# A change to a kernel

A Trainium2 kernel in Tile for eight cores. Each change is traced through the code before it is run; then its result is given, and at the end why.

## The inputs

From the reference program:

~~~python
D_MODEL = 1024
BATCH = 1
SEQ = 1024
DEPTH = 1
CHUNK = 64
Q_BLOCK = 128
SPARSE_Q_BLOCK = 64
D_MIX = D_MODEL
A_HEADS = 4
A_QK_DIM = 64
A_V_DIM = 2 * A_QK_DIM
A_WIDTH = A_HEADS * A_V_DIM
A_QK_WIDTH = A_HEADS * 2 * A_QK_DIM
B_HEADS = 8
B_HEAD_DIM = 64
B_WIDTH = B_HEADS * B_HEAD_DIM
IDX_HEADS = 4
IDX_DIM = 64
TOPK_MAX = 256
N_BUCKETS = 32
MAX_DISTANCE = 128
N_BIAS_HEADS = A_HEADS + B_HEADS
EPS = 1e-6
SPLIT_SIZES = (A_QK_WIDTH, A_QK_WIDTH, A_WIDTH, A_WIDTH,
               B_WIDTH, B_WIDTH, B_WIDTH, B_WIDTH,
               IDX_HEADS * IDX_DIM, IDX_DIM, IDX_HEADS)
D_IN_PROJ = sum(SPLIT_SIZES)
kernel_name = "hybrid_diffattn_dsa_streaming_block"
_drawn_inputs = setup_float32
def setup_float32(seed: int = 0) -> dict:
    key = jax.random.key(0)
    ks = jax.random.split(key, 12)
    f32 = jnp.float32
    x = jax.random.normal(ks[0], (BATCH, SEQ, D_MODEL), f32)
    norm_w = 1.0 + 0.01 * jax.random.normal(ks[1], (DEPTH, D_MODEL), f32)
    w_in = jax.random.normal(ks[2], (DEPTH, D_MODEL, D_IN_PROJ), f32) * D_MODEL ** -0.5
    w_out = jax.random.normal(ks[3], (DEPTH, D_MIX, D_MODEL), f32) * D_MIX ** -0.5
    lambda_q1 = 0.1 * jax.random.normal(ks[4], (DEPTH, A_QK_DIM), f32)
    lambda_k1 = 0.1 * jax.random.normal(ks[5], (DEPTH, A_QK_DIM), f32)
    lambda_q2 = 0.1 * jax.random.normal(ks[6], (DEPTH, A_QK_DIM), f32)
    lambda_k2 = 0.1 * jax.random.normal(ks[7], (DEPTH, A_QK_DIM), f32)
    subln_w = 1.0 + 0.01 * jax.random.normal(ks[8], (DEPTH, A_V_DIM), f32)
    rel_bias = 0.5 * jax.random.normal(ks[9], (N_BUCKETS, N_BIAS_HEADS), f32)
    final_norm_w = 1.0 + 0.01 * jax.random.normal(ks[10], (D_MODEL,), f32)
    return {"x": x, "norm_w": norm_w, "w_in": w_in, "w_out": w_out,
            "lambda_q1": lambda_q1, "lambda_k1": lambda_k1,
            "lambda_q2": lambda_q2, "lambda_k2": lambda_k2,
            "subln_w": subln_w, "rel_bias": rel_bias, "final_norm_w": final_norm_w}
def setup_float32(seed=0):
    import zlib
    import numpy as np
    out = dict(_drawn_inputs(seed))
    spreads = {}
    factors = {'norm_w': 6.452,
     'lambda_k1': 5.597,
     'lambda_q2': 5.953,
     'subln_w': 8.0,
     'final_norm_w': 5.843}
    for name, (base, spread) in spreads.items():
        noise = np.random.default_rng([zlib.crc32(name.encode()), seed]).standard_normal(out[name].shape)
        drawn = base * np.exp(spread * noise) if base else spread * noise
        out[name] = __import__('jax').numpy.asarray(drawn.astype(out[name].dtype))
    for name, factor in factors.items():
        out[name] = (out[name] * factor).astype(out[name].dtype)
    return out
def setup_inputs():
    return {k: jnp.asarray(v).astype(jnp.bfloat16) for k, v in setup_float32(0).items()}
~~~

## The kernel

This version passes the check below.

~~~python
import numpy as np
import ml_dtypes
import concourse.bass as bass
from concourse import mybir
F32 = mybir.dt.float32
F16 = mybir.dt.float16
BF = mybir.dt.bfloat16
ACT = mybir.ActivationFunctionType
ALU = mybir.AluOpType
AX = mybir.AxisListType
GROUPS = [list(range(8))]
BUCKET_STEPS = [(-90, 14), (-63, 13), (-45, 12), (-31, 11), (-22, 10), (-15, 9), (-11, 8), (-7, 7), (-6, 6),
                (-5, 5), (-4, 4), (-3, 3), (-2, 2), (-1, 1), (0, 0), (1, 17), (2, 18), (3, 19), (4, 20), (5, 21),
                (6, 22), (7, 23), (8, 24), (12, 25), (16, 26), (23, 27), (32, 28), (46, 29), (64, 30), (91, 31)]
NEG = -60000.0
OFF = dict(aq=0, ak=512, av=1024, ag=1536, bq=2048, bk=2560, bv=3072, bg=3584, idx=4096)
ROUNDS = 7
Z0 = 0.45
OUTER = 33.0
def input_shard_spec():
    return {}
def _bucket_onehot():
    rel = np.arange(-255, 129)
    b = np.full(rel.shape, 15)
    for start, v in BUCKET_STEPS:
        b[rel >= start] = v
    e = np.zeros((32, rel.size), np.float32)
    e[b, np.arange(rel.size)] += 1.0
    e[15, :] -= 1.0
    return e.astype(ml_dtypes.bfloat16)
def _norm_ppf(q):
    from statistics import NormalDist
    return NormalDist().inv_cdf(q)
def _row_table():
    tab = np.zeros((8, 128, 4), np.float32)
    for c in range(8):
        for p in range(128):
            ext = c * 128 + 64 + (64 if p >= 64 else 0)
            q = 1.0 - 256.0 / ext if ext > 256 else 0.02
            tab[c, p] = (ext, 1.0 / ext, _norm_ppf(min(max(q, 0.02), 0.98)) - Z0, 0.0)
    return tab
def kernel(tc, ins, outs):
    nc = tc.nc
    V, S, G, T, D = nc.vector, nc.scalar, nc.gpsimd, nc.tensor, nc.sync
    x, w_in, w_out = ins["x"], ins["w_in"], ins["w_out"]
    out = outs[0]
    eye = np.eye(128, dtype=np.float32)
    c_idf = nc.inline_tensor(eye, "c_idf")
    c_idb = nc.inline_tensor(eye.astype(ml_dtypes.bfloat16), "c_idb")
    c_idh = nc.inline_tensor(np.concatenate([eye, eye[::-1]], 1).astype(np.float16), "c_idh")
    c_oneh = nc.inline_tensor(_bucket_onehot(), "c_oneh")
    c_row = nc.inline_tensor(_row_table(), "c_row")
    c_iota = nc.inline_tensor(np.broadcast_to(np.arange(1024, dtype=np.float16), (128, 1024)).copy(), "c_iota")
    bias_dram = nc.dram_tensor("bias_scratch", [12, 384], F16)
    pid_s = nc.sync.partition_id()
    pid_g = nc.gpsimd.partition_id()
    xr = x[0].rearrange("(t p) d -> t p d", p=128)
    wv = w_in[0].rearrange("(k p) e -> p k e", p=128)
    with tc.sbuf_pool(name="per", bufs=1) as per, tc.sbuf_pool(name="wk", bufs=2) as wk, \
            tc.sbuf_pool(name="sm", bufs=4) as sm, \
            tc.psum_pool(name="ps", bufs=2) as ps, tc.psum_pool(name="pt", bufs=2) as pt, \
            tc.psum_pool(name="po", bufs=2) as po:
        def P(shape, dt, name, tag=None):
            return per.tile(shape, dt, name=name, tag=tag or name)
        idb = P([128, 128], BF, "idb")
        D.dma_start(out=idb[:], in_=c_idb[:, :])
        nw = P([128, 8], BF, "nw")
        D.dma_start(out=nw[:], in_=ins["norm_w"][0].rearrange("(k p) -> p k", p=128))
        wkw = P([128, 8, 68], BF, "wkw")
        D.dma_start(out=wkw[:], in_=wv[:, :, 4352:4420])
        xin = P([128, 8, 1024], BF, "xin", "g_xin")
        for t in range(4):
            D.dma_start(out=xin[:, t, :], in_=xr[t])
        wqi = P([128, 8, 256], BF, "wqi", "g_wqi")
        D.dma_start(out=wqi[:], in_=wv[:, :, 4096:4352])
        xown = P([128, 1024], BF, "xown")
        D.dma_start(out=xown[:], in_=x[0][bass.ds(pid_s * 128, 128), :])
        for t in range(4, 8):
            D.dma_start(out=xin[:, t, :], in_=xr[t])
        idf = P([128, 128], F32, "idf")
        D.dma_start(out=idf[:], in_=c_idf[:, :])
        rowt = P([128, 4], F32, "rowt")
        D.dma_start(out=rowt[:], in_=c_row[bass.ds(pid_s, 1), :, :].rearrange("o p f -> (o p) f"))
        iota = P([128, 1024], F16, "iota")
        D.dma_start(out=iota[:], in_=c_iota[:, :])
        oneh = P([32, 384], BF, "oneh")
        D.dma_start(out=oneh[:], in_=c_oneh[:, :])
        relb = P([32, 12], BF, "relb")
        D.dma_start(out=relb[:], in_=ins["rel_bias"][:, :])
        wraw = P([128, 8, 576], BF, "wraw", "g_wraw")
        for dst, n, off in ((0, 64, pid_s * 64 + OFF["bk"]), (64, 64, pid_s * 64 + OFF["ak"]),
                            (128, 64, pid_s * 64 + OFF["bq"]), (192, 64, pid_s * 64 + OFF["aq"]),
                            (256, 128, (pid_s // 2) * 128 + OFF["av"]), (384, 64, pid_s * 64 + OFF["bv"]),
                            (448, 64, pid_s * 64 + OFF["ag"]), (512, 64, pid_s * 64 + OFF["bg"])):
            D.dma_start(out=wraw[:, :, dst:dst + n], in_=wv[:, :, bass.ds(off, n)])
        idhx = P([128, 256], F16, "idhx")
        D.dma_start(out=idhx[:], in_=c_idh[:, :])
        idh, exh = idhx[:, 0:128], idhx[:, 128:256]
        lamt = P([128, 4, 64], BF, "lamt")
        for i, nme in enumerate(("lambda_q1", "lambda_k1", "lambda_q2", "lambda_k2")):
            D.dma_start(out=lamt[:, i, :], in_=ins[nme][0].partition_broadcast(128))
        subw = P([128, 128], BF, "subw")
        D.dma_start(out=subw[:], in_=ins["subln_w"][0].partition_broadcast(128))
        fnw = P([128, 1024], BF, "fnw")
        D.dma_start(out=fnw[:], in_=ins["final_norm_w"][:].partition_broadcast(128))
        ones = P([128, 128], F32, "ones")
        G.memset(ones[:], 1.0)
        mhalf = P([128, 8], F32, "mhalf")
        G.memset(mhalf[:], -0.5)
        half = P([128, 1], F32, "half")
        G.memset(half[:], 0.5)
        nwf = P([128, 8], F32, "nwf")
        V.tensor_copy(out=nwf[:], in_=nw[:])
        w32 = P([128, 8, 64], F32, "w32", "g_w32")
        wkhl = P([128, 8, 128], BF, "wkhl", "g_wk")
        V.tensor_tensor(out=w32[:], in0=wkw[:, :, 0:64], in1=nwf[:].unsqueeze(2).to_broadcast([128, 8, 64]), op=ALU.mult)
        V.tensor_copy(out=wkhl[:, :, 0:64], in_=w32[:])
        V.tensor_tensor(out=wkhl[:, :, 64:128], in0=w32[:], in1=wkhl[:, :, 0:64], op=ALU.subtract)
        xT = P([128, 8, 1024], BF, "xT", "g_xT")
        ssq = P([128, 8], F32, "ssq")
        rcol = P([128, 8], F32, "rcol")
        rbc = P([128, 1024], F32, "rbc")
        KA = P([128, 1024], F16, "KA", "g_KA")
        KB = P([128, 1024], F16, "KB", "g_KB")
        QA = P([128, 4, 128], F16, "QA")
        QB = P([128, 4, 128], F16, "QB")
        sc = P([128, 1024], F32, "sc")
        gcol = P([128, 1], F32, "gcol")
        iw = P([128, 4], F32, "iw")
        def transposes(src, dst):
            tp = pt.tile([128, 8, 128], BF, name="tp", tag="t")
            for k in range(8):
                T.transpose(tp[:, k, :], src[:, k * 128:(k + 1) * 128], idb[:])
            return tp
        def xtile(t):
            tp = transposes(xin[:, t, :], None)
            V.tensor_copy(out=xT[:, :, t * 128:(t + 1) * 128], in_=tp[:])
            junk = wk.tile([128, 1024], BF, name="junk")
            S.activation(out=junk[:], in_=xin[:, t, :], func=ACT.Square, accum_out=ssq[:, t:t + 1])
        kps = ps.tile([128, 1024], F32, name="s")
        def ik_mm(n):
            for k in range(8):
                T.matmul(kps[:, n * 512:(n + 1) * 512], lhsT=wkhl[:, k, :], rhs=xT[:, k, n * 512:(n + 1) * 512], start=(k == 0), stop=(k == 7))
        def ik_evac(n):
            sl = slice(n * 512, (n + 1) * 512)
            S.activation(out=KA[:, sl], in_=kps[:, sl], func=ACT.Copy, scale=gcol[:])
            S.activation(out=KB[0:64, sl], in_=kps[0:64, sl], func=ACT.Copy, scale=gcol[0:64])
            V.scalar_tensor_tensor(out=KB[64:128, sl], in0=kps[0:64, sl], scalar=gcol[0:64], in1=KA[0:64, sl], op0=ALU.mult, op1=ALU.subtract)
        def scores(n):
            sl = slice(n * 512, (n + 1) * 512)
            for h in range(4):
                lp = po.tile([128, 512], F32, name="o")
                T.matmul(lp[:], lhsT=QA[:, h, :], rhs=KA[:, sl], start=True, stop=False)
                T.matmul(lp[:], lhsT=QB[:, h, :], rhs=KB[:, sl], start=False, stop=True)
                rl = wk.tile([128, 512], F32, name="rl", bufs=3)
                S.activation(out=rl[:], in_=lp[:], func=ACT.Relu)
                if h == 0:
                    V.tensor_scalar(out=sc[:, sl], in0=rl[:], scalar1=iw[:, 0:1], scalar2=None, op0=ALU.mult)
                else:
                    V.scalar_tensor_tensor(out=sc[:, sl], in0=rl[:], scalar=iw[:, h:h + 1], in1=sc[:, sl], op0=ALU.mult, op1=ALU.add)
        for t in range(4):
            xtile(t)
        ik_mm(0)
        junk = wk.tile([128, 1024], BF, name="junk")
        ssqo = P([128, 1], F32, "ssqo")
        S.activation(out=junk[:], in_=xown[:], func=ACT.Square, accum_out=ssqo[:])
        gp = po.tile([128, 512], F32, name="o")
        T.matmul(gp[:, 0:1], lhsT=ones[:], rhs=ssqo[:], start=True, stop=True)
        gm = P([128, 1], F32, "gm")
        V.tensor_scalar(out=gm[:], in0=gp[:, 0:1], scalar1=1.0 / 131072, scalar2=1e-6, op0=ALU.mult, op1=ALU.add)
        G.tensor_tensor(out=gcol[:], in0=gm[:], in1=mhalf[:, 0:1], op=ALU.pow)
        tpo = transposes(xown[:], None)
        xs32 = P([128, 8, 128], F32, "xs32", "g_low")
        xsh = P([128, 8, 128], BF, "xsh", "g_xsh")
        xsl = P([128, 8, 128], BF, "xsl", "g_xsl")
        V.tensor_tensor(out=xs32[:], in0=tpo[:], in1=nwf[:].unsqueeze(2).to_broadcast([128, 8, 128]), op=ALU.mult)
        V.tensor_copy(out=xsh[:], in_=xs32[:])
        V.tensor_tensor(out=xsl[:], in0=xs32[:], in1=xsh[:], op=ALU.subtract)
        qps = po.tile([128, 512], F32, name="o")
        for pr_ in range(2):
            for g, xs in enumerate((xsh, xsl)):
                for k in range(8):
                    T.matmul(qps[:, pr_ * 128:(pr_ + 1) * 128], lhsT=wqi[:, k, pr_ * 128:(pr_ + 1) * 128], rhs=xs[:, k, :], start=(g == 0 and k == 0), stop=(g == 1 and k == 7))
        wps = po.tile([128, 512], F32, name="o")
        for g, xs in enumerate((xsh, xsl)):
            for k in range(8):
                T.matmul(wps[:, 0:4], lhsT=xs[:, k, :], rhs=wkw[:, k, 64:68], start=(g == 0 and k == 0), stop=(g == 1 and k == 7))
        for s_ in range(2):
            src = qps[s_ * 64:(s_ + 1) * 64, 0:256].rearrange("p (a f) -> p a f", a=2)
            for d in range(2):
                dst = QA[d * 64:(d + 1) * 64, s_::2, :]
                if d == 0:
                    V.tensor_scalar(out=dst, in0=src, scalar1=gcol[s_ * 64:(s_ + 1) * 64], scalar2=None, op0=ALU.mult)
                else:
                    S.activation(out=dst, in_=src, func=ACT.Copy, scale=gcol[s_ * 64:(s_ + 1) * 64])
            V.scalar_tensor_tensor(out=QB[0:64, s_::2, :], in0=src, scalar=gcol[s_ * 64:(s_ + 1) * 64], in1=QA[s_ * 64:(s_ + 1) * 64, s_::2, :], op0=ALU.mult, op1=ALU.subtract)
        G.tensor_copy(out=QB[64:128], in_=QA[64:128])
        V.tensor_copy(out=iw[:], in_=wps[:, 0:4])
        ik_evac(0)
        for t in range(4, 8):
            xtile(t)
        ik_mm(1)
        scores(0)
        ik_evac(1)
        scores(1)
        V.tensor_scalar(out=ssq[:], in0=ssq[:], scalar1=1.0 / 1024, scalar2=1e-6, op0=ALU.mult, op1=ALU.add)
        G.tensor_tensor(out=rcol[:], in0=ssq[:], in1=mhalf[:], op=ALU.pow)
        rhalf = P([128, 8], F32, "rhalf")
        G.tensor_scalar(out=rhalf[:], in0=rcol[:], scalar1=0.5, scalar2=0.0, op0=ALU.mult, op1=ALU.add)
        rps = ps.tile([128, 1024], F32, name="s")
        for t in range(8):
            T.matmul(rps[:, t * 128:(t + 1) * 128], lhsT=rcol[:, t:t + 1].to_broadcast([128, 128]), rhs=idf[:], start=True, stop=True)
        S.copy(out=rbc[:], in_=rps[:])
        alw = P([128, 1024], F32, "alw", "g_alw")
        V.tensor_scalar(out=alw[:], in0=iota[:], scalar1=rowt[:, 0:1], scalar2=None, op0=ALU.is_lt)
        pen = P([128, 1024], F32, "pen", "g_pen")
        G.tensor_scalar(out=pen[:], in0=alw[:], scalar1=-1.0, scalar2=1e30, op0=ALU.add, op1=ALU.mult)
        rbm = P([128, 1024], F32, "rbm", "g_rbm")
        G.tensor_tensor(out=rbm[:], in0=alw[:], in1=rbc[:], op=ALU.mult)
        s1, s2 = P([128, 1], F32, "s1"), P([128, 1], F32, "s2")
        V.scalar_tensor_tensor(out=sc[:], in0=sc[:], scalar=1.0, in1=rbm[:], op0=ALU.mult, op1=ALU.mult, accum_out=s1[:])
        junk = wk.tile([128, 1024], BF, name="junk")
        S.activation(out=junk[:], in_=sc[:], func=ACT.Square, accum_out=s2[:])
        V.tensor_tensor(out=sc[:], in0=sc[:], in1=pen[:], op=ALU.add)
        mu, sg_ = P([128, 1], F32, "mu"), P([128, 1], F32, "sg_")
        m2 = P([128, 1], F32, "m2")
        V.tensor_scalar(out=mu[:], in0=s1[:], scalar1=rowt[:, 1:2], scalar2=None, op0=ALU.mult)
        V.scalar_tensor_tensor(out=m2[:], in0=mu[:], scalar=mu[:], in1=mu[:], op0=ALU.mult, op1=ALU.bypass)
        V.scalar_tensor_tensor(out=sg_[:], in0=s2[:], scalar=rowt[:, 1:2], in1=m2[:], op0=ALU.mult, op1=ALU.subtract)
        V.tensor_scalar(out=sg_[:], in0=sg_[:], scalar1=1e-30, scalar2=None, op0=ALU.max)
        G.tensor_tensor(out=sg_[:], in0=sg_[:], in1=half[:], op=ALU.pow)
        lo, t1, nt2 = P([128, 1], F32, "lo"), P([128, 1], F32, "t1"), P([128, 1], F32, "nt2")
        w3 = P([128, 1], F32, "w3")
        b1, b2, c1, c2 = (P([128, 1], F32, n_) for n_ in ("b1", "b2", "c1", "c2"))
        cj = P([128, 1024], BF, "cj")
        V.scalar_tensor_tensor(out=t1[:], in0=sg_[:], scalar=rowt[:, 2:3], in1=mu[:], op0=ALU.mult, op1=ALU.add)
        V.scalar_tensor_tensor(out=nt2[:], in0=sg_[:], scalar=-2 * Z0, in1=t1[:], op0=ALU.mult, op1=ALU.subtract)
        V.scalar_tensor_tensor(out=lo[:], in0=sg_[:], scalar=-OUTER, in1=t1[:], op0=ALU.mult, op1=ALU.add)
        def probe():
            V.tensor_scalar(out=cj[:], in0=sc[:], scalar1=t1[:], scalar2=None, op0=ALU.is_ge, op1=ALU.add, accum_out=c1[:])
            jk = wk.tile([128, 1024], BF, name="junk")
            S.activation(out=jk[:], in_=sc[:], func=ACT.Sign, bias=nt2[:], accum_out=c2[:])
        probe()
        d_ = P([128, 1], F32, "d_")
        V.tensor_scalar(out=b1[:], in0=c1[:], scalar1=256.0, scalar2=None, op0=ALU.is_ge)
        V.tensor_scalar(out=b2[:], in0=c2[:], scalar1=-512.0, scalar2=None, op0=ALU.is_ge)
        V.tensor_tensor(out=d_[:], in0=b1[:], in1=b2[:], op=ALU.subtract)
        V.tensor_scalar(out=w3[:], in0=d_[:], scalar1=(2 * Z0 - OUTER) / 3, scalar2=OUTER / 3, op0=ALU.mult, op1=ALU.add)
        V.tensor_tensor(out=w3[:], in0=w3[:], in1=sg_[:], op=ALU.mult)
        V.tensor_scalar(out=b1[:], in0=b1[:], scalar1=OUTER, scalar2=None, op0=ALU.mult)
        V.scalar_tensor_tensor(out=b1[:], in0=b2[:], scalar=2 * Z0, in1=b1[:], op0=ALU.mult, op1=ALU.add)
        V.scalar_tensor_tensor(out=lo[:], in0=b1[:], scalar=sg_[:], in1=lo[:], op0=ALU.mult, op1=ALU.add)
        for r_ in range(ROUNDS):
            V.tensor_tensor(out=t1[:], in0=lo[:], in1=w3[:], op=ALU.add)
            V.scalar_tensor_tensor(out=nt2[:], in0=w3[:], scalar=-1.0, in1=t1[:], op0=ALU.mult, op1=ALU.subtract)
            probe()
            V.tensor_scalar(out=b1[:], in0=c1[:], scalar1=256.0, scalar2=w3[:], op0=ALU.is_ge, op1=ALU.mult)
            V.tensor_scalar(out=b2[:], in0=c2[:], scalar1=-512.0, scalar2=w3[:], op0=ALU.is_ge, op1=ALU.mult)
            V.scalar_tensor_tensor(out=lo[:], in0=b1[:], scalar=b2[:], in1=lo[:], op0=ALU.add, op1=ALU.add)
            if r_ < ROUNDS - 1:
                V.tensor_scalar(out=w3[:], in0=w3[:], scalar1=1.0 / 3, scalar2=None, op0=ALU.mult)
        hi, nhi = P([128, 1], F32, "hi"), P([128, 1], F32, "nhi")
        V.tensor_tensor(out=hi[:], in0=lo[:], in1=w3[:], op=ALU.add)
        V.tensor_scalar(out=nhi[:], in0=hi[:], scalar1=-1.0, scalar2=None, op0=ALU.mult)
        jk = wk.tile([128, 1024], BF, name="junk")
        chi = P([128, 1], F32, "chi")
        S.activation(out=jk[:], in_=sc[:], func=ACT.Sign, bias=nhi[:], accum_out=chi[:])
        low = P([128, 1024], F32, "low", "g_low")
        V.tensor_scalar(out=low[:], in0=sc[:], scalar1=hi[:], scalar2=-2e30, op0=ALU.is_ge, op1=ALU.mult)
        V.tensor_tensor(out=low[:], in0=low[:], in1=sc[:], op=ALU.add)
        m8 = P([128, 8], F32, "m8")
        V.max(out=m8[:], in_=low[:])
        need = P([128, 1], F32, "need")
        V.tensor_scalar(out=need[:], in0=chi[:], scalar1=-0.5, scalar2=-257.0, op0=ALU.mult, op1=ALU.add)
        V.tensor_scalar(out=need[:], in0=need[:], scalar1=7.0, scalar2=None, op0=ALU.min)
        sel8 = P([128, 8], F32, "sel8")
        thr = P([128, 1], F32, "thr")
        V.scalar_tensor_tensor(out=sel8[:], in0=iota[:, 0:8], scalar=need[:], in1=m8[:], op0=ALU.is_equal, op1=ALU.mult, accum_out=thr[:])
        V.tensor_scalar(out=thr[:], in0=thr[:], scalar1=-1e29, scalar2=None, op0=ALU.max)
        eq = P([128, 1024], F16, "eq", "g_xsh")
        V.tensor_scalar(out=eq[:], in0=sc[:], scalar1=thr[:], scalar2=None, op0=ALU.is_equal)
        nthr = P([128, 1], F32, "nthr")
        G.tensor_scalar(out=nthr[:], in0=thr[:], scalar1=-1.0, scalar2=0.0, op0=ALU.mult, op1=ALU.add)
        sgn = P([128, 1024], BF, "sgn", "g_KA")
        S.activation(out=sgn[:], in_=sc[:], func=ACT.Sign, bias=nthr[:])
        cgt = P([128, 1], F32, "cgt")
        V.tensor_scalar(out=sel8[:], in0=m8[:], scalar1=thr[:], scalar2=None, op0=ALU.is_gt, op1=ALU.add, accum_out=cgt[:])
        V.tensor_scalar(out=chi[:], in0=chi[:], scalar1=0.5, scalar2=512.0, op0=ALU.mult, op1=ALU.add)
        V.tensor_tensor(out=cgt[:], in0=cgt[:], in1=chi[:], op=ALU.add)
        run = P([128, 1024], F16, "run", "g_xsl")
        V.tensor_tensor_scan(out=run[:], data0=eq[:], data1=cj[:], initial=cgt[:], op0=ALU.add, op1=ALU.bypass)
        V.tensor_scalar(out=run[:], in0=run[:], scalar1=256.0, scalar2=None, op0=ALU.is_le)
        wsel = P([128, 1024], BF, "wsel", "g_KB")
        V.tensor_tensor(out=wsel[:], in0=run[:], in1=sgn[:], op=ALU.add)
        msk = P([128, 1024], BF, "msk")
        V.tensor_scalar(out=msk[:], in0=wsel[:], scalar1=1.0, scalar2=-NEG, op0=ALU.is_lt, op1=ALU.mult)
        wall = P([128, 8, 576], F16, "wall")
        for k in range(8):
            V.tensor_scalar(out=wall[:, k, :], in0=wraw[:, k, :], scalar1=nwf[:, k:k + 1], scalar2=None, op0=ALU.mult)
        wo = P([128, 8, 1024], BF, "wo", "g_xin")
        D.dma_start(out=wo[:], in_=w_out[0].rearrange("(k p) e -> p k e", p=128))
        qT, kT = P([128, 1024], F16, "qT"), P([128, 1024], F16, "kT")
        for dst, c0, sc_ in ((kT, 0, 1.0), (qT, 128, 0.125)):
            pp = ps.tile([128, 1024], F32, name="s")
            for n in range(2):
                for k in range(8):
                    T.matmul(pp[:, n * 512:(n + 1) * 512], lhsT=wall[:, k, c0:c0 + 128], rhs=xT[:, k, n * 512:(n + 1) * 512], start=(k == 0), stop=(k == 7))
            V.scalar_tensor_tensor(out=dst[:], in0=pp[:], scalar=sc_, in1=rbc[:], op0=ALU.mult, op1=ALU.mult)
        kAll = P([64, 8, 1024], F16, "kAll")
        qAll = P([64, 8, 128], F16, "qAll")
        with tc.collective(replica_groups=GROUPS, shared_outs=[kAll[:], qAll[:]], sems=2) as cc:
            ra, rb = cc.sems
            ia = cc.remote_dma_broadcast_einops(kAll[:], kT[0:64, :], remote_sem=ra, repeat="R p f -> S p R f")
            ib = cc.remote_dma_broadcast_einops(qAll[:], qT[0:64, :].rearrange("p (s f) -> p s f", s=8), remote_sem=rb, rearrange="R p S f -> S p R f")
            cc.wait_inc(ra, ia, acquire=[kAll[:]])
            cc.wait_inc(rb, ib, acquire=[qAll[:]])
        vv = P([128, 8, 128], F16, "vv")
        vB = P([128, 8, 64], F16, "vB")
        gg = P([128, 8, 128], F16, "gg")
        th = P([128, 8, 128], F16, "th")
        for t in range(8):
            pv = po.tile([128, 512], F32, name="o")
            for k in range(8):
                T.matmul(pv[:, 0:320], lhsT=xT[:, k, t * 128:(t + 1) * 128], rhs=wall[:, k, 256:576], start=(k == 0), stop=(k == 7))
            S.activation(out=vv[:, t, :], in_=pv[:, 0:128], func=ACT.Copy, scale=rcol[:, t:t + 1])
            S.activation(out=vB[:, t, :], in_=pv[:, 128:192], func=ACT.Copy, scale=rcol[:, t:t + 1])
            S.activation(out=gg[:, t, :], in_=pv[:, 192:320], func=ACT.Copy, scale=rcol[:, t:t + 1])
            S.activation(out=th[:, t, :], in_=pv[:, 192:320], func=ACT.Tanh, scale=rhalf[:, t:t + 1])
        vAll = P([128, 8, 512], F16, "vAll", "g_wraw")
        with tc.collective(replica_groups=GROUPS, shared_outs=[vAll[:]], sems=1) as cc:
            (ra,) = cc.sems
            ia = cc.remote_dma_broadcast_einops(vAll[:], vB[:].rearrange("p t f -> p (t f)"), remote_sem=ra, repeat="R p f -> S p R f")
            cc.wait_inc(ra, ia, acquire=[vAll[:]])
        sendA = P([128, 8, 256], F16, "sendA", "g_wqi")
        G.tensor_scalar(out=th[:], in0=th[:], scalar1=1.0, scalar2=0.5, op0=ALU.add, op1=ALU.mult)
        G.tensor_tensor(out=sendA[:, :, 128:256], in0=th[:], in1=gg[:], op=ALU.mult)
        pb = po.tile([128, 512], F32, name="o")
        T.matmul(pb[0:12, 0:384], lhsT=relb[:], rhs=oneh[:], start=True, stop=True)
        bsb = P([12, 384], F16, "bsb")
        S.copy(out=bsb[:], in_=pb[0:12, 0:384])
        D.dma_start(out=bias_dram[:, :], in_=bsb[:])
        hank = P([128, 256], F16, "hank")
        src = bias_dram[bass.ds(pid_s // 2, 1), :]
        D.dma_start(out=hank[:], in_=bass.AP(src.tensor, src.offset, [[1, 128], [1, 256]]))
        G.memset(hank[64:128, 192:256], NEG)
        toep = P([128, 8, 256], F16, "toep", "g_pen")
        bd = bias_dram[:, :]
        hankB = P([128, 8, 256], F16, "hankB", "g_low")
        D.dma_start(out=hankB[:], in_=bass.AP(bd.tensor, 4 * 384, [[1, 128], [384, 8], [1, 256]]))
        for u in range(2):
            sp = ps.tile([128, 1024], F32, name="s")
            for n in range(2):
                h0 = u * 4 + n * 2
                T.matmul(sp[:, n * 512:(n + 1) * 512], lhsT=exh, rhs=hankB[:, h0:h0 + 2, :], start=True, stop=True)
            S.copy(out=toep[:, u * 4:(u + 1) * 4, :], in_=sp[:].rearrange("p (a f) -> p a f", a=4))
        lpr = P([128, 2, 64], F32, "lpr")
        G.tensor_tensor(out=lpr[:], in0=lamt[:, 0::2, :], in1=lamt[:, 1::2, :], op=ALU.mult)
        lsum = P([128, 2], F32, "lsum")
        V.tensor_reduce(out=lsum[:], in_=lpr[:], axis=AX.X, op=ALU.add)
        lexp = P([128, 2], F32, "lexp")
        S.activation(out=lexp[:], in_=lsum[:], func=ACT.Exp)
        nlam = P([128, 1], F32, "nlam")
        V.tensor_scalar(out=nlam[:], in0=lexp[:, 1:2], scalar1=lexp[:, 0:1], scalar2=-0.2, op0=ALU.subtract, op1=ALU.add)
        sw = P([128, 128], F32, "sw")
        G.tensor_scalar(out=sw[:], in0=subw[:], scalar1=0.8, scalar2=0.0, op0=ALU.mult, op1=ALU.add)
        for i in range(8):
            w = (i + 1) * 128
            sp = ps.tile([128, 1024], F32, name="s")
            b0 = max(0, (i - 1) * 128)
            for c0 in range(0, w, 512):
                c1 = min(w, c0 + 512)
                a0, a1 = max(b0, c0), min(w, c1)
                T.matmul(sp[:, c0:c1], lhsT=qT[64:128, i * 128:(i + 1) * 128], rhs=kT[64:128, c0:c1], start=True, stop=a1 <= a0)
                if a1 > a0:
                    h0 = a0 - (i - 1) * 128
                    T.matmul(sp[:, a0:a1], lhsT=exh, rhs=hank[:, h0:h0 + a1 - a0], start=False, stop=True)
            nm = sm.tile([128, 1], F32, name="nm")
            V.tensor_reduce(out=nm[:], in_=sp[:, 0:w], axis=AX.X, op=ALU.max, negate=True)
            pr = wk.tile([128, 1024], F16, name="pr")
            su = sm.tile([128, 1], F32, name="su")
            S.activation(out=pr[:, 0:w], in_=sp[:, 0:w], func=ACT.Exp, bias=nm[:], accum_out=su[:])
            rs = sm.tile([128, 1], F32, name="rs")
            V.reciprocal(out=rs[:], in_=su[:])
            tp = pt.tile([128, 8, 128], F16, name="tp", tag="t")
            for j in range(i + 1):
                T.transpose(tp[:, j, :], pr[:, j * 128:(j + 1) * 128], idh)
            pT = wk.tile([128, 8, 128], F16, name="pT")
            S.copy(out=pT[:, 0:i + 1, :], in_=tp[:, 0:i + 1, :])
            op = po.tile([128, 512], F32, name="o")
            for j in range(i + 1):
                T.matmul(op[:, 0:128], lhsT=pT[:, j, :], rhs=vv[:, j, :], start=(j == 0), stop=(j == i))
            S.activation(out=sendA[:, i, 0:128], in_=op[:, 0:128], func=ACT.Copy, scale=rs[:])
        recvA = P([128, 8, 256], F16, "recvA", "g_rbm")
        with tc.collective(replica_groups=GROUPS, shared_outs=[recvA[:]], sems=1) as cc:
            (ra,) = cc.sems
            ia = cc.remote_dma_broadcast_einops(recvA[:], sendA[:], remote_sem=ra, rearrange="R p S f -> S p R f")
            cc.wait_inc(ra, ia, acquire=[recvA[:]])
        sneg = P([128, 8, 1152], F32, "sneg")
        G.memset(sneg[:, :, 0:128], 0.0)
        for h in range(8):
            sp = ps.tile([128, 1024], F32, name="s")
            for n in range(2):
                T.matmul(sp[:, n * 512:(n + 1) * 512], lhsT=qAll[:, h, :], rhs=kAll[:, h, n * 512:(n + 1) * 512], start=True, stop=True)
            S.activation(out=sneg[:, h, 128:1152], in_=sp[:], func=ACT.Copy, scale=-1.0)
            win = sneg[:, h, bass.ds(pid_g * 128, 256)]
            G.tensor_tensor(out=win, in0=win, in1=toep[:, h, :], op=ALU.subtract)
        ad = P([128, 4, 128], F32, "ad", "g_KA")
        V.scalar_tensor_tensor(out=ad[:], in0=recvA[:, 1::2, 0:128], scalar=nlam[:], in1=recvA[:, 0::2, 0:128], op0=ALU.mult, op1=ALU.add)
        asq = P([128, 4, 128], F32, "asq", "g_KB")
        G.tensor_tensor(out=asq[:], in0=ad[:], in1=ad[:], op=ALU.mult)
        ams = P([128, 4], F32, "ams")
        V.tensor_reduce(out=ams[:], in_=asq[:], axis=AX.X, op=ALU.add)
        V.tensor_scalar(out=ams[:], in0=ams[:], scalar1=1.0 / 128, scalar2=1e-6, op0=ALU.mult, op1=ALU.add)
        G.tensor_tensor(out=ams[:], in0=ams[:], in1=mhalf[:, 0:4], op=ALU.pow)
        gs = P([128, 4, 128], F32, "gs", "g_w32")
        for h in range(4):
            G.tensor_tensor(out=gs[:, h, :].rearrange("p (a b) -> p a b", a=2), in0=recvA[:, 2 * h:2 * h + 2, 128:192],
                            in1=sw[:].rearrange("p (a b) -> p a b", a=2), op=ALU.mult)
        mixA = P([128, 4, 128], F16, "mixA")
        for h in range(4):
            V.scalar_tensor_tensor(out=mixA[:, h, :], in0=ad[:, h, :], scalar=ams[:, h:h + 1], in1=gs[:, h, :], op0=ALU.mult, op1=ALU.mult)
        tpm = pt.tile([128, 8, 128], F16, name="tp", tag="t")
        for h in range(4):
            T.transpose(tpm[:, h, :], mixA[:, h, :], idh)
        mT = P([128, 8, 128], F16, "mT", "g_wk")
        S.copy(out=mT[:, 0:4, :], in_=tpm[:, 0:4, :])
        yp = ps.tile([128, 1024], F32, name="s")
        for n in range(2):
            for k in range(4):
                T.matmul(yp[:, n * 512:(n + 1) * 512], lhsT=mT[:, k, :], rhs=wo[:, k, n * 512:(n + 1) * 512], start=(k == 0), stop=False)
        mixB = P([128, 8, 64], F16, "mixB")
        for h in range(8):
            sw_ = sneg[:, h, 128:1152]
            nm = sm.tile([128, 1], F32, name="nm")
            V.tensor_tensor_reduce(out=sw_, in0=sw_, in1=msk[:], scale=1.0, scalar=3.0e38, op0=ALU.add, op1=ALU.min, accum_out=nm[:])
            pr = wk.tile([128, 1024], F16, name="pr")
            su = sm.tile([128, 1], F32, name="su")
            S.activation(out=pr[:], in_=sw_, func=ACT.Exp, bias=nm[:], scale=-1.0, accum_out=su[:])
            rs = sm.tile([128, 1], F32, name="rs")
            V.reciprocal(out=rs[:], in_=su[:])
            tp = pt.tile([128, 8, 128], F16, name="tp", tag="t")
            for j in range(8):
                T.transpose(tp[:, j, :], pr[:, j * 128:(j + 1) * 128], idh)
            pT = wk.tile([128, 8, 128], F16, name="pT")
            (V.tensor_copy if h % 2 else S.copy)(out=pT[:], in_=tp[:])
            op = po.tile([128, 512], F32, name="o")
            for j in range(8):
                T.matmul(op[:, 0:64], lhsT=pT[:, j, :], rhs=vAll[:, h, j * 64:(j + 1) * 64], start=(j == 0), stop=(j == 7))
            V.scalar_tensor_tensor(out=mixB[:, h, :], in0=op[:, 0:64], scalar=rs[:], in1=recvA[:, h, 192:256], op0=ALU.mult, op1=ALU.mult)
        tpm2 = pt.tile([128, 8, 128], F16, name="tp", tag="t")
        for h in range(4):
            T.transpose(tpm2[:, h, :], mixB[:, 2 * h:2 * h + 2, :].rearrange("p a b -> p (a b)"), idh)
        S.copy(out=mT[:, 4:8, :], in_=tpm2[:, 0:4, :])
        for n in range(2):
            for k in range(4, 8):
                T.matmul(yp[:, n * 512:(n + 1) * 512], lhsT=mT[:, k, :], rhs=wo[:, k, n * 512:(n + 1) * 512], start=False, stop=(k == 7))
        y = P([128, 1024], F32, "y", "g_alw")
        V.tensor_tensor(out=y[:], in0=yp[:], in1=xown[:], op=ALU.add)
        junk = wk.tile([128, 1024], BF, name="junk")
        yss = P([128, 1], F32, "yss")
        S.activation(out=junk[:], in_=y[:], func=ACT.Square, accum_out=yss[:])
        V.tensor_scalar(out=yss[:], in0=yss[:], scalar1=1.0 / 1024, scalar2=1e-6, op0=ALU.mult, op1=ALU.add)
        G.tensor_tensor(out=yss[:], in0=yss[:], in1=mhalf[:, 0:1], op=ALU.pow)
        yo = P([128, 1024], BF, "yo", "g_xsh")
        V.scalar_tensor_tensor(out=yo[:], in0=y[:], scalar=yss[:], in1=fnw[:], op0=ALU.mult, op1=ALU.mult)
        fin = P([128, 8, 1024], BF, "fin", "g_xT")
        with tc.collective(replica_groups=GROUPS, shared_outs=[fin[:]], sems=1) as cc:
            (ra,) = cc.sems
            ia = cc.remote_dma_broadcast_einops(fin[:], yo[:], remote_sem=ra, repeat="R p f -> S p R f")
            cc.wait_inc(ra, ia, acquire=[fin[:]])
        D.dma_start(out=out[0].rearrange("(r p) d -> p r d", p=128), in_=fin[:])
~~~

## The check

Each version is built for the chip and then run in the instruction-level simulator with its race detector on. The run must end, and the outputs must be finite and agree with the reference within bounds. A version can fail by a data race, a semaphore race, a deadlock, NaN or inf, wrong values, a read of memory that it has not written, or a refusal by the build. The simulator fills memory that was never written with NaN and refuses most reads of bytes that still belong to an earlier tile. Tile gives a tile its slot at its first write; tiles of one tag take their slots in the order in which the code first writes them, while other ready work may be reordered; a deadlock over slots is found when the kernel is built.

## Change 1, to the kernel above

~~~diff
--- before.py
+++ after.py
@@ -2,6 +2,8 @@
 import ml_dtypes
 import concourse.bass as bass
 from concourse import mybir
+from concourse.libnrt import PhysicalAddress
+from concourse.replica_groups import get_dma_mask_from_physical, logical_to_physical_core_id
 F32 = mybir.dt.float32
 F16 = mybir.dt.float16
 BF = mybir.dt.bfloat16
@@ -466,6 +468,16 @@
         fin = P([128, 8, 1024], BF, "fin", "g_xT")
         with tc.collective(replica_groups=GROUPS, shared_outs=[fin[:]], sems=1) as cc:
             (ra,) = cc.sems
-            ia = cc.remote_dma_broadcast_einops(fin[:], yo[:], remote_sem=ra, repeat="R p f -> S p R f")
-            cc.wait_inc(ra, ia, acquire=[fin[:]])
-        D.dma_start(out=out[0].rearrange("(r p) d -> p r d", p=128), in_=fin[:])
+            for arm in tc.SwitchCoreId([mybir.EngineType.Pool, mybir.EngineType.SP]):
+                rank = arm.logical % 8
+                node = arm.pa.node_id
+                cores = [logical_to_physical_core_id(arm.logical - rank + r, node) for r in range(8)]
+                masks = [get_dma_mask_from_physical(cores[r], cores[0]) for r in range(8)]
+                if rank:
+                    root = PhysicalAddress.from_phys(cores[0], node_id=node)
+                    cc.remote_dma(fin[:, rank, :], yo[:], remote_sem=ra, pid=root.pnc, routing_id=root.rid, dma_engine_mask=masks[rank])
+                else:
+                    cc.wait_entry_barrier(synchronizes=[fin[:]])
+                    cc.wait_inc(ra, sum(m.bit_count() for m in masks[1:]), acquire=[fin[:]])
+                    D.dma_start(out=out[0, 0:128, :], in_=yo[:])
+                    D.dma_start(out=out[0, 128:1024, :].rearrange("(r p) d -> p r d", p=128), in_=fin[:, 1:8, :])
~~~

### Trace

1. The diff, hunk by hunk.
 - Hunk 1 adds imports: `PhysicalAddress`, `get_dma_mask_from_physical`, `logical_to_physical_core_id`. No buffer is touched.
 - Hunk 2 removes the broadcast of `yo` into every core's `fin`, the wait that all cores performed, and the store of the whole `out` by every core.
 - Hunk 2 adds a switch over core ids on Pool and SP. Seven arms send `yo` with `cc.remote_dma` into `fin[:, rank, :]` of core 0. The rank 0 arm waits for entry and for `ra`, then issues two stores to `out`.
 - Touched: `fin` (tag `g_xT`), `yo` (tag `g_xsh`), semaphore `ra`, DRAM `out`. No PSUM bank, no new tile, no new pool tag.

2. Imports and names. The new names `rank`, `node`, `cores`, `masks`, `root`, `arm` and the comprehension variables `r`, `m` replace no name used later, because the collective is the end of the kernel. `P`, `D` and `ra` keep their meaning. Whether the imported functions exist with these signatures is decided outside the printed lines.

3. Rank arithmetic. `GROUPS` is one group of 0..7.
 - For `arm.logical = 0`, `rank` is 0 and `cores` lists physical ids of logical 0..7.
 - For `arm.logical = 3`, `rank` is 3, `arm.logical - rank + r` gives 0..7 again, and `cores[0]` is the root.
 - For `arm.logical = 7`, `rank` is 7 with the same list.
 Every sender names the same root, and `masks[r]` is computed in every arm from the same pair `(cores[r], cores[0])`. Sender 3's `masks[3]` therefore equals the root's `masks[3]`, given one node.

4. Shapes. `yo` is [128, 1024] BF, 2048 bytes per partition. `fin[:, rank, :]` is [128, 1024] BF, so source and destination match and no cast occurs.
 - Rank 1 writes bytes 2048..4095 of each partition of `fin` on core 0.
 - Rank 4 writes 8192..10239.
 - Rank 7 writes 14336..16383.
 The seven writes are disjoint, so no order among them is needed.
 Partitions come from dim 0 on both sides, as the Trainium skill's SBUF page requires of operands.

5. Does the root read a part of `fin` that nobody writes? Slice 0 has no writer, since rank 0 sends nothing. The root's stores are `out[0, 0:128, :]` from `yo[:]` and rows 128..1023 from `fin[:, 1:8, :]`. Slice 0 is not read. Row 128 takes slice 1, partition 0; row 512 takes slice 4, partition 0; row 1023 takes slice 7, partition 127. `128:1024` is 896 rows, 7 times 128, and the rearranged destination is [128, 7, 1024], equal to the source. Closed.

6. Is `yo` complete on the root before its direct store? `V.scalar_tensor_tensor(out=yo[:], ...)` writes it and `D.dma_start(... in_=yo[:])` reads the same tile, so Tile's tracked dependency orders the two. The senders' `cc.remote_dma(..., yo[:], ...)` reads it through the same tile. The two root stores write disjoint rows of `out`, so they need no mutual order. Both operands are SBUF to DRAM on the SP queue, without cast, accumulate or transpose. Legal.

7. Can a remote write land in `fin` on core 0 while `xT` still occupies that slot? `xT` is read last by the `pv` matmuls of `for t in range(8)`, which precede `sendA` and thus the whole exchange behind `recvA`. `yo` on any core needs `recvA`, which needs `sendA` from every core including core 0. `sendA[:, :, 128:256]` is computed from `th` and `gg`, evacuated from all eight `pv` groups. So core 0's reads of `xT` finish before its `sendA` leaves, and before any peer has `yo`. The data path itself orders the reuse. The collective also still declares `shared_outs=[fin[:]]`, and the root arm has `cc.wait_entry_barrier(synchronizes=[fin[:]])`.

8. Does the entry handshake still pair up? The root has no send of its own, and it calls the wait explicitly. The senders have no explicit entry wait; their `cc.remote_dma` sits inside the same collective. How that call waits is not printed. No printed line shows a core waiting for something that another arm omits: senders do not wait on `ra`, and the root waits only on what the seven send.

9. Semaphore count. The old code used the value returned by the send; the new code waits for `sum(m.bit_count() for m in masks[1:])`. With masks of b1..b7 bits, sender r uses `dma_engine_mask=masks[rank]` and each engine in use finishes with its own +1, as the Trainium skill's DMA page describes: each participating engine posts one strongly ordered increment after its data. The total is b1 + ... + b7, reached only when every engine of every sender has posted. Could a lower mix meet the wait early? No: the threshold equals the whole total, so all increments are needed. The same page warns about two DMAs sharing one semaphore with an intermediate threshold; here the threshold is the final one, so the warning does not bite. Whether the builder posts exactly one per mask bit is not printed, but both sides use the same masks.

10. Waits removed with the old block. Cores 1..7 lose `cc.wait_inc(ra, ...)`, but nothing is sent to them and no read of `fin` follows there. The root's `acquire=[fin[:]]` stands before `D.dma_start` of `fin[:, 1:8, :]`. Closed.

11. Crossbar hazard: the DMA page forbids remote writes beside a DMA transpose. Every transpose here is `T.transpose`, on TensorE, so no such pair exists.

12. Output on cores 1..7. Is `out` still complete? Only core 0 stores it; the other cores leave theirs unwritten. Should the check read every core's `out`, unwritten memory would be NaN. The check's text speaks of "the outputs" without naming cores, so the printed lines do not decide this. Nothing in the kernel reads `out` back. On core 0, all 1024 rows are written once, with the same bits as before.

13. Weighing. No race, count error or shape error was found. The riskiest access is the root's read of `fin[:, 1:8, :]`, closed by `cc.wait_inc(ra, sum(...), acquire=[fin[:]])` with the full total. The remaining risk is first that outputs of cores 1..7 are compared (NaN), then the unseen handshake in `cc.remote_dma`. The forecast is a pass, with the root's output taken as the result.

Verdict before the run: it passes the check (chance of passing: 66 in 100).

### Result

The version passed the check.

## Why change 1 passed

A near version read memory that it had not written, or went out of bounds:

~~~text
concourse.bass_interp.WorkerFailure: Worker process crashed during simulation: 2 (exit code 1), 3 (exit code 1)
Worker 2 raised RuntimeError: Attempt to read data for sbuf tensor fin_1322 (id: 219) accessed memory that's potentially conflicting with
- xT_178 (line 66, id: 28)
(The other workers' errors are in this exception's `raised`, and on stderr.)
~~~

From that version to this one:

~~~diff
--- before.py
+++ after.py
@@ -469,5 +469,5 @@
         with tc.collective(replica_groups=GROUPS, shared_outs=[fin[:]], sems=1) as cc:
             (ra,) = cc.sems
-            for arm in tc.SwitchCoreId([mybir.EngineType.Pool]):
+            for arm in tc.SwitchCoreId([mybir.EngineType.Pool, mybir.EngineType.SP]):
                 rank = arm.logical % 8
                 node = arm.pa.node_id
@@ -480,4 +480,4 @@
                     cc.wait_entry_barrier(synchronizes=[fin[:]])
                     cc.wait_inc(ra, sum(m.bit_count() for m in masks[1:]), acquire=[fin[:]])
-        D.dma_start(out=out[0, 0:128, :], in_=yo[:])
-        D.dma_start(out=out[0, 128:1024, :].rearrange("(r p) d -> p r d", p=128), in_=fin[:, 1:8, :])
+                    D.dma_start(out=out[0, 0:128, :], in_=yo[:])
+                    D.dma_start(out=out[0, 128:1024, :].rearrange("(r p) d -> p r d", p=128), in_=fin[:, 1:8, :])
~~~

The change could most easily have broken at the reads of `fin`. Only on core 0 does `fin` get contents: the other seven arms send into it, and the rank 0 arm alone has `cc.wait_entry_barrier(synchronizes=[fin[:]])` and `cc.wait_inc(ra, sum(m.bit_count() for m in masks[1:]), acquire=[fin[:]])`. On the other cores nothing makes the local `fin` valid, and its slot, tag `g_xT`, was last `xT`.

In the near version both stores stood after the switch, so every core executed `in_=fin[:, 1:8, :]`. The message shows this on worker 2: a read of `fin_1322` hits bytes "potentially conflicting with" `xT_178`. Worker 3 crashed too, but its error is not printed. On a core other than core 0 no one writes `fin`. A dependent after the join waits for the largest count over the arms, and the join pads the other arms up to it, so that wait passes there without any data having arrived.

Here the stores stand inside the `else:` arm, and SP joins Pool in `SwitchCoreId`, so the SP queue branches as well. Cores 1 to 7 send `yo` and read no `fin`. Core 0 reads only slices 1 to 7, each with one sender, and an arm's dependent waits for that arm's count. `acquire=` holds the store until the whole total has arrived. Slice 0 is never read, since rows 0 to 127 come from `yo`. The deciding rule, that a read of bytes still belonging to an earlier tile is refused, comes from the check and the message.

On a chip. No chip run of this version is shown, and a pass in the simulator leaves that open.

The trace in hindsight. The forecast was right. Steps 5 and 10 decided it: slice 0 is unread, and on cores 1 to 7 "no read of `fin` follows there".

Recounted: 2048 bytes per partition per slice; rank 4 at 8192 to 10239; 896 rows, 7 times 128.

Step 7 argues that core 0's `xT` reads end before any peer holds `yo`; that holds through `sendA` and `recvA`.

Steps 2, 8, 9 and 12 rested on left-out lines: the imports, the senders' entry handshake, one increment per mask bit, and which cores' `out` is compared. The pass settles these for the simulator only. Step 10 did not say why the store's place inside the arm matters, which the near version shows.

To carry over. When an exchange that filled a buffer on every core is narrowed to fill it on one root, check that every later read of that buffer is inside the root's arm, with the issuing engine in the switch, and covers only slices some sender writes, unless the reading core has written those bytes of the buffer itself.
